# A change to a kernel

A Trainium2 kernel in Tile for eight cores. Each change is traced through the code before it is run; then its result is given, and at the end why.

## The inputs

From the reference program:

~~~python
D_MODEL = 1024
BATCH = 1
SEQ = 1024
DEPTH = 1
CHUNK = 64
MEM_LEN = 256
CONV_DIM = D_MODEL
CONV_WIDTH = 3
SB_HEADS = 16
SB_HEAD_DIM = 64
SB_DIM = SB_HEADS * SB_HEAD_DIM
SB_BLOCK = 128
X_HEADS = 4
X_HEAD_DIM = 256
X_DIM = X_HEADS * X_HEAD_DIM
N_BRANCH = 3
D_FF = 4 * D_MODEL
EPS = 1e-6
IN_SPLITS = [CONV_DIM, CONV_DIM, CONV_DIM, SB_DIM, SB_DIM, SB_DIM, X_DIM, N_BRANCH * D_MODEL]
IN_COLS = int(sum(IN_SPLITS))
kernel_name = "hybrid_conv_stickbreaking_memxattn_block"
_drawn_inputs = setup_float32
def setup_float32(seed: int = 0) -> dict:
    key = jax.random.key(0)
    ks = jax.random.split(key, 20)
    f32 = jnp.float32
    def nrm(k, shape, fan_in):
        return jax.random.normal(k, shape, f32) * (fan_in ** -0.5)
    def gain(k, shape):
        return 1.0 + 0.02 * jax.random.normal(k, shape, f32)
    L = DEPTH
    return {
        "x": jax.random.normal(ks[0], (BATCH, SEQ, D_MODEL), f32),
        "mem": jax.random.normal(ks[1], (BATCH, MEM_LEN, D_MODEL), f32),
        "g_mix": gain(ks[2], (L, D_MODEL)),
        "g_mem": gain(ks[3], (L, D_MODEL)),
        "w_in": nrm(ks[4], (L, D_MODEL, IN_COLS), D_MODEL),
        "conv_w": nrm(ks[5], (L, CONV_WIDTH, CONV_DIM), CONV_WIDTH),
        "w_conv_out": nrm(ks[6], (L, CONV_DIM, D_MODEL), CONV_DIM),
        "w_sb_out": nrm(ks[7], (L, SB_DIM, D_MODEL), SB_DIM),
        "q_norm_g": gain(ks[8], (L, X_HEAD_DIM)),
        "k_norm_g": gain(ks[9], (L, X_HEAD_DIM)),
        "w_mem_kv": nrm(ks[10], (L, D_MODEL, 2 * X_DIM), D_MODEL),
        "w_x_out": nrm(ks[11], (L, X_DIM, D_MODEL), X_DIM),
        "w_out": nrm(ks[12], (L, D_MODEL, D_MODEL), D_MODEL),
        "g_mlp": gain(ks[13], (L, D_MODEL)),
        "w_up": nrm(ks[14], (L, D_MODEL, D_FF), D_MODEL),
        "w_down": nrm(ks[15], (L, D_FF, D_MODEL), D_FF),
    }
def setup_float32(seed=0):
    import zlib
    import numpy as np
    out = dict(_drawn_inputs(seed))
    spreads = {}
    factors = {'g_mix': 2.896, 'g_mem': 8.0, 'q_norm_g': 8.0, 'k_norm_g': 8.0, 'g_mlp': 12.154}
    for name, (base, spread) in spreads.items():
        noise = np.random.default_rng([zlib.crc32(name.encode()), seed]).standard_normal(out[name].shape)
        drawn = base * np.exp(spread * noise) if base else spread * noise
        out[name] = __import__('jax').numpy.asarray(drawn.astype(out[name].dtype))
    for name, factor in factors.items():
        out[name] = (out[name] * factor).astype(out[name].dtype)
    return out
def setup_inputs():
    return {k: jnp.asarray(v).astype(jnp.bfloat16) for k, v in setup_float32(0).items()}
~~~

## The kernel

This version passes the check below.

~~~python
import concourse.bass as bass
import concourse.tile as tile
from concourse import mybir
from concourse.masks import make_identity
BF = mybir.dt.bfloat16
F16 = mybir.dt.float16
F32 = mybir.dt.float32
ACT = mybir.ActivationFunctionType
ALU = mybir.AluOpType
AX = mybir.AxisListType
GROUPS = [list(range(8))]
EPS = 1e-6
ZMAX = 44.0
NBIG = 15
NBIG2 = 3
FILL = [(1, 1), (1, 1), (1, 1), (1, 1), (1, 1), (1, 1)] + [(2, 1)] * 8
def input_shard_spec():
    eight = ("core_a", "core_b", "hbm")
    return {
        "w_mem_kv": (None, None, eight),
        "conv_w": (None, None, eight),
        "x": (None, eight, None),
    }
def kernel(tc, ins, outs):
    nc = tc.nc
    ENG = mybir.EngineType
    with tc.manual_schedule(engines={ENG.PE, ENG.Activation, ENG.DVE, ENG.Pool, ENG.SP}):
        _kernel(tc, nc, ins, outs)
def _kernel(tc, nc, ins, outs):
    x = ins["x"][0]
    mem = ins["mem"][0]
    w_in = ins["w_in"][0]
    out = outs[0][0]
    chain = []
    def after(d, first):
        tc.add_manual_dep(
            d.ins, first.ins.name,
            mybir.DependencyInfo(mybir.DependencyClass.Sync, mybir.DependencyReason.DATA),
            reason="pace the loads",
        )
    pace = [3]
    def load(depth=0, **dma):
        d = nc.sync.dma_start(**dma)
        depth = depth or pace[0]
        if len(chain) >= depth:
            after(d, chain[-depth])
        chain.append(d)
    with (
        tc.tile_pool(name="const", bufs=1) as const,
        tc.tile_pool(name="keep", bufs=1) as keep,
        tc.tile_pool(name="wbig", bufs=NBIG) as wbig,
    ):
        psum_cm = tc.tile_pool(name="psum", bufs=1, space=bass.MemoryType.PSUM)
        psum = psum_cm.__enter__()
        def ps(name, shape=(128, 512), dt=F32, tag="ps", bufs=3):
            return psum.tile(list(shape), dt, tag=tag, name=name, bufs=bufs)
        def slot(name, pool=wbig):
            return pool.tile([128, 4096], BF, tag="w", name=name)
        def whalf(t, src, h):
            src = src.rearrange("(k p) n -> p k n", p=128)
            v = t[:].rearrange("p (k n) -> p k n", k=4)
            for q in range(2):
                load(out=v[:, 2 * q : 2 * q + 2, :], in_=src[:, 4 * h + 2 * q : 4 * h + 2 * q + 2, :])
            return v
        def wdown(t, i, h):
            src = ins["w_down"][0][:, 256 * i : 256 * i + 256].rearrange("(k p) n -> p k n", p=128)
            v = t[:].rearrange("p (k n) -> p k n", k=16)
            for q in range(2):
                load(out=v[:, 8 * q : 8 * q + 8, :], in_=src[:, 16 * h + 8 * q : 16 * h + 8 * q + 8, :])
            return v
        kvall = slot("kvall")[:].rearrange("p (r f) -> p r f", r=8)
        wt = {}
        wt["w_x_out"] = [slot(f"w_x_out{h}") for h in range(2)]
        hT = [slot(f"hT{h}")[:].rearrange("p (r k t) -> p r k t", r=8, k=4) for h in range(2)]
        for nm in ("w_conv_out", "w_sb_out", "w_out"):
            wt[nm] = [slot(f"{nm}{h}") for h in range(2)]
        pa_cm = tc.tile_pool(name="pha", bufs=1)
        pa = pa_cm.__enter__()
        p0_cm = tc.tile_pool(name="p0", bufs=1)
        p0 = p0_cm.__enter__()
        warm = p0.tile([128, 512], BF, name="warm")
        nc.vector.memset(warm[:], 0.0)
        pwarm = ps("pwarm")
        def spin(n, cols=512):
            for _ in range(n):
                nc.tensor.matmul(pwarm[:, 0:cols], warm[:, 0:128], warm[:, 0:cols], start=True, stop=True)
        memt = [p0.tile([128, 1024], BF, name=f"memt{i}") for i in range(2)]
        nc.scalar.dma_start(out=memt[0][:], in_=mem[0:128, :])
        nc.scalar.preload_act_table_set("natural_log_exp_and_others")
        xown = p0.tile([128, 1024], BF, name="xown")
        load(out=xown[:], in_=x)
        vga = const.tile([16, 128], BF, name="vga")
        for i, nm in enumerate(("g_mix", "g_mem")):
            nc.sync.dma_start(out=vga[8 * i : 8 * i + 8, :], in_=ins[nm].rearrange("o (k p) -> (o k) p", p=128))
        load(out=memt[1][:], in_=mem[128:256, :])
        wkv = p0.tile([128, 8, 256], BF, name="wkv")
        load(out=wkv[:], in_=ins["w_mem_kv"][0].rearrange("(k p) n -> p k n", p=128))
        sp_id = nc.sync.partition_id()
        wg = {}
        def load_win(name, group, parts=1):
            t = pa.tile([128, 8, 128], BF, tag="win", name="w_" + name, bufs=7)
            n = 8 // parts
            for i in range(parts):
                load(
                    out=t[:, n * i : n * i + n],
                    in_=w_in[128 * n * i : 128 * n * i + 128 * n, bass.ds(sp_id * 128 + group * 1024, 128)].rearrange(
                        "(k p) n -> p k n", p=128
                    ),
                )
            wg[name] = t
        load_win("q", 3)
        load_win("k", 4, 2)
        k_loads = chain[-2:]
        load_win("v", 5)
        ident = const.tile([128, 128], BF, name="ident")
        make_identity(nc, ident[:])
        vec = const.tile([15, 128], BF, name="vec")
        epsc = const.tile([128, 1], F32, name="epsc")
        nc.vector.memset(epsc[:], EPS)
        onesb = const.tile([128, 1], BF, name="onesb")
        nc.vector.memset(onesb[:], 1.0)
        tri = const.tile([128, 128], F16, name="tri")
        ones = const.tile([128, 128], F16, name="ones")
        msk = const.tile([128, 128], F32, name="msk")
        nc.vector.memset(ones[:], -1.0)
        nc.vector.memset(msk[:], ZMAX)
        gmix = const.tile([128, 16], F32, name="gmix")
        vcol = const.tile([128, 15], F32, name="vcol")
        gqk = const.tile([128, 2], F32, name="gqk")
        def rstd_of(pool, ss, n, width, name):
            r = pool.tile([128, width], F32, tag="rstd", name=name, bufs=4)
            nc.scalar.activation(out=r[:], in_=ss, func=ACT.Ln, scale=1.0 / n, bias=epsc[:])
            nc.scalar.activation(out=r[:], in_=r[:], func=ACT.Exp, scale=-0.5)
            return r
        ox = keep.tile([128, 8, 128], BF, name="ox")
        xoT = keep.tile([128, 8, 128], BF, name="xoT")
        mg = keep.tile([128, 8, 128], F32, name="mg")
        names = ("h0", "h1", "kv", "q", "g2", "u", "g0", "g1", "s")
        recv = {n: keep.tile([128, 8, 128], BF, name="recv_" + n)[:] for n in names[3:]}
        recv["kv"] = kvall
        for h in range(2):
            recv[f"h{h}"] = hT[h].rearrange("p r k t -> p r (k t)")
        qT = pa.tile([128, 1024], BF, name="qT")
        kT = pa.tile([128, 1024], BF, name="kT")
        vt = pa.tile([128, 8, 128], BF, name="vt")
        pay = pa.tile([128, 512], BF, name="pay")
        cc_cm = tc.collective(
            replica_groups=GROUPS, shared_outs=[recv[n] for n in names], sems=len(names) + 1, stream="a"
        )
        cc = cc_cm.__enter__()
        nc.gpsimd.dma_start(out=vec[8:10, :], in_=ins["q_norm_g"].rearrange("o (k p) -> (o k) p", p=128))
        nc.gpsimd.dma_start(out=vec[10:12, :], in_=ins["k_norm_g"].rearrange("o (k p) -> (o k) p", p=128))
        nc.gpsimd.dma_start(out=vec[0:8, :], in_=ins["g_mlp"].rearrange("o (k p) -> (o k) p", p=128))
        nc.gpsimd.dma_start(out=vec[12:15, :], in_=ins["conv_w"][0])
        def exchange(n, src, **how):
            sem = cc.sems[names.index(n)]
            local = cc.sems[-1] if n in ("h0", "h1") else None
            inc = cc.remote_dma_broadcast_einops(recv[n], src, remote_sem=sem, local_sem=local, **how)
            cc.wait_inc(sem, inc, acquire=[recv[n]])
        def a2a(n, src):
            exchange(n, src[:], rearrange="R P S F -> S P R F")
        spin(12, 256)
        pga = ps("pga", (128, 16), BF)
        nc.tensor.transpose(pga[:], vga[:], ident[0:16, 0:16])
        def stats(src, ss):
            junk = p0.tile([128, 1024], BF, tag="junk", name="junk", bufs=1)
            nc.scalar.activation(out=junk[:], in_=src[:], func=ACT.Square, accum_out=ss)
        def transp(src, dst, g, ks=range(8), tag="z"):
            pt = ps("pt", (128, 8, 128), BF, tag=tag, bufs=2 if tag == "z" else 3)
            for i, k in enumerate(ks):
                nc.tensor.transpose(pt[:, i, :], src[:, k * 128 : k * 128 + 128], ident[:])
            n = len(ks)
            if g is None:
                nc.scalar.activation(out=dst, in_=pt[:, 0:n, :], func=ACT.Copy)
            else:
                return nc.vector.tensor_tensor(
                    out=dst, in0=pt[:, 0:n, :], in1=g.unsqueeze(2).to_broadcast([128, n, 128]), op=ALU.mult
                )
        memT = p0.tile([128, 8, 256], BF, name="memT")
        mss = p0.tile([128, 2], F32, name="mss")
        oss = p0.tile([128, 2], F32, name="oss")
        orst = p0.tile([128, 1], F32, name="orst")
        ajunk = p0.tile([128, 1024], BF, name="ajunk")
        cut = 640
        nc.scalar.activation(out=ajunk[:, 0:cut], in_=xown[:, 0:cut], func=ACT.Square, accum_out=oss[:, 0:1])
        nc.vector.scalar_tensor_tensor(
            out=ajunk[:, cut:1024], in0=xown[:, cut:1024], scalar=1.0, in1=xown[:, cut:1024],
            op0=ALU.mult, op1=ALU.mult, accum_out=oss[:, 1:2],
        )
        nc.vector.tensor_scalar(
            out=oss[:, 1:2], in0=oss[:, 1:2], scalar1=1.0 / 1024, scalar2=EPS, op0=ALU.mult, op1=ALU.add
        )
        nc.vector.tensor_copy(out=gmix[:], in_=pga[:])
        nc.scalar.activation(out=orst[:], in_=oss[:, 0:1], func=ACT.Ln, scale=1.0 / 1024, bias=oss[:, 1:2])
        nc.scalar.activation(out=orst[:], in_=orst[:], func=ACT.Exp, scale=-0.5)
        hn = [p0.tile([128, 512], BF, name=f"hn{h}") for h in range(2)]
        hown = p0.tile([128, 8, 128], BF, name="hown")
        spin(16, 64)
        for h in range(2):
            nc.vector.tensor_scalar(
                out=hn[h][:], in0=xown[:, 512 * h : 512 * h + 512], scalar1=orst[:], scalar2=None, op0=ALU.mult
            )
        for h in range(2):
            pt = ps("pt", (128, 4, 128), BF, tag="z", bufs=2)
            for k in range(4):
                nc.tensor.transpose(pt[:, k, :], hn[h][:, k * 128 : k * 128 + 128], ident[:])
            if h == 0:
                t = nc.vector.tensor_tensor(
                    out=hown[:, 0:4, :], in0=pt[:], in1=gmix[:, 0:4].unsqueeze(2).to_broadcast([128, 4, 128]),
                    op=ALU.mult,
                )
                after(k_loads[0], t)
                for i in range(2):
                    stats(memt[i], mss[:, i : i + 1])
            else:
                for k in range(4):
                    nc.scalar.activation(
                        out=hown[:, 4 + k, :], in_=pt[:, k, :], func=ACT.Copy, scale=gmix[:, 4 + k : 5 + k]
                    )
            exchange(
                f"h{h}", hown[:, 4 * h : 4 * h + 4, :].rearrange("p k t -> p (k t)"), repeat="R P F -> S P R F"
            )
        nc.gpsimd.affine_select(
            out=tri[:], in_=ones[:], compare_op=ALU.is_ge, fill=0.0, base=0,
            pattern=[[-1, 128]], channel_multiplier=1,
        )
        nc.gpsimd.affine_select(
            out=msk[:], in_=msk[:], compare_op=ALU.is_gt, fill=-30000.0, base=0,
            pattern=[[1, 128]], channel_multiplier=-1,
        )
        load_win("xq", 6)
        for nm, g in (("ch", 0), ("cb", 1), ("cc", 2), ("g2", 9), ("g0", 7)):
            load_win(nm, g)
        W = {}
        W["w_x_out"] = [whalf(wt["w_x_out"][h], ins["w_x_out"][0], h) for h in range(2)]
        load_win("g1", 8)
        for nm in ("w_conv_out", "w_sb_out", "w_out"):
            W[nm] = [whalf(wt[nm][h], ins[nm][0], h) for h in range(2)]
        def wup_half(i, h, pool=wbig):
            return whalf(slot(f"wup{i}_{h}", pool), ins["w_up"][0][:, i * 1024 : i * 1024 + 1024], h)
        pace[0] = 2
        wup = [[wup_half(i, h) for h in range(2)] for i in range(4)]
        wdn = [[wdown(slot("wdn0_0"), 0, 0)], [], [], []]
        for i in range(2):
            t = transp(memt[i], memT[:, :, i * 128 : i * 128 + 128], gmix[:, 8:16], tag="z" if i else "ps")
        after(k_loads[1], t)
        rm = rstd_of(p0, mss[:], 1024, 2, "rm")
        pk = ps("pk", (128, 2, 256))
        buf = p0.tile([128, 2, 512], BF, name="buf")
        kvf = p0.tile([128, 2, 256], F32, name="kvf")
        kss = p0.tile([128, 2], F32, name="kss")
        kj = p0.tile([128, 256], BF, name="kj")
        for i in range(2):
            for k in range(8):
                nc.tensor.matmul(
                    pk[:, i, :], memT[:, k, i * 128 : i * 128 + 128], wkv[:, k, :], start=(k == 0), stop=(k == 7)
                )
            if i == 0:
                transp(xown, xoT[:], None)
        pv = ps("pv", (128, 15), BF)
        nc.tensor.transpose(pv[:, 0:15], vec[:], ident[0:15, 0:15])
        nc.vector.tensor_copy(out=vcol[:], in_=pv[:, 0:15])
        nc.vector.scalar_tensor_tensor(
            out=gqk[:], in0=vcol[:, 8:10], scalar=1.0 / 16.0, in1=vcol[:, 10:12], op0=ALU.mult, op1=ALU.mult
        )
        for i in range(2):
            nc.vector.tensor_scalar(
                out=kvf[:, i, :], in0=pk[:, i, :], scalar1=rm[:, i : i + 1], scalar2=None, op0=ALU.mult
            )
            nc.scalar.activation(out=kj[:], in_=kvf[:, i, :], func=ACT.Square, accum_out=kss[:, i : i + 1])
        nc.gpsimd.tensor_copy(out=buf[:, 1, :], in_=kvf[:].rearrange("p a b -> p (a b)"))
        rk = rstd_of(p0, kss[:], 256, 2, "rk")
        kn = p0.tile([128, 2, 256], BF, name="kn")
        for i in range(2):
            nc.vector.tensor_scalar(
                out=kn[:, i, :], in0=kvf[:, i, :], scalar1=rk[:, i : i + 1], scalar2=None, op0=ALU.mult
            )
        dv_id = nc.vector.partition_id()
        def kv_tail():
            pkt = ps("pkt", (128, 2, 256), BF)
            for i in range(2):
                for d in range(2):
                    nc.tensor.transpose(pkt[:, d, i * 128 : i * 128 + 128], kn[:, i, d * 128 : d * 128 + 128], ident[:])
            for d in range(2):
                nc.vector.tensor_scalar(
                    out=buf[:, 0, d * 256 : d * 256 + 256], in0=pkt[:, d, :], scalar1=gqk[:, d : d + 1],
                    scalar2=None, op0=ALU.mult,
                )
            nc.vector.tensor_copy(
                out=pay[:], in_=buf[:].rearrange("p a b -> p (a b)")[:, bass.ds((dv_id // 4) * 512, 512)]
            )
            cc.wait_inc(
                cc.sems[-1], 2 * nc.gpsimd.remote_dma_broadcast_local_sem_inc, acquire_for_writing=[hown[:]],
                block_collective=True,
            )
            exchange("kv", pay[:], repeat="R P F -> S P R F")
        def proj(name, j, done, p=None):
            p = ps("p_" + name)[:] if p is None else p
            def part(a):
                for k in range(4):
                    nc.tensor.matmul(
                        p.rearrange("p (r t) -> p r t", r=4), wg[name][:, 4 * a + k, :],
                        hT[a][:, 4 * j : 4 * j + 4, k, :], start=(a + k == 0), stop=(a + k == 4),
                    )
            part(0)
            yield
            part(1)
            done(p)
            yield
        pq = ps("p_q", (128, 2, 512), tag="z", bufs=2)
        def q_proj(j):
            def q_done(p):
                if j == 1:
                    nc.scalar.activation(out=qT[:, 0:512], in_=pq[:, 0, :], func=ACT.Copy, scale=0.125)
                    nc.vector.tensor_scalar(
                        out=qT[:, 512:1024], in0=pq[:, 1, :], scalar1=0.125, scalar2=None, op0=ALU.mult
                    )
            yield from proj("q", j, q_done, pq[:, j, :])
        def k_proj(j):
            def k_done(p):
                nc.vector.tensor_copy(out=kT[:, j * 512 : j * 512 + 512], in_=p[:])
            yield from proj("k", j, k_done)
        def v_proj(j):
            move = (lambda o, i: nc.scalar.activation(out=o, in_=i, func=ACT.Copy)) if j == 0 else (
                lambda o, i: nc.vector.tensor_copy(out=o, in_=i))
            p = ps("p_v", (128, 4, 128))
            for i in range(4):
                tt = 4 * j + i
                for k in range(8):
                    nc.tensor.matmul(
                        p[:, i, :], hT[k // 4][:, tt, k % 4, :], wg["v"][:, k, :], start=(k == 0), stop=(k == 7)
                    )
                if i % 2:
                    if i == 3:
                        move(vt[:, 4 * j : 4 * j + 4, :], p[:])
                    yield
        def run(g, n=10**6):
            for _ in range(n):
                if next(g, 0) == 0:
                    return
        Q = [q_proj(j) for j in range(2)]
        K = [k_proj(j) for j in range(2)]
        for g in Q + K:
            run(g, 1)
        for g in Q:
            run(g)
        kv_tail()
        for g in K:
            run(g)
        run(v_proj(0))
        p0_cm.__exit__(None, None, None)
        p1_cm = tc.tile_pool(name="p1", bufs=1, reuse_waits="tile")
        p1 = p1_cm.__enter__()
        def snd(name):
            return p1.tile([128, 8, 128], BF, tag="snd", name=name, bufs=4)
        def half(t, j):
            return t[:, 4 * j : 4 * j + 4, :].rearrange("p a b -> p (a b)")
        soon = []
        def later(*steps):
            soon.append(list(steps))
        def tick():
            for steps in list(soon):
                steps.pop(0)()
                if not steps:
                    soon.remove(steps)
        def xq_work():
            qxT = snd("qxT")
            for j in range(2):
                def done(p, j=j):
                    nc.vector.tensor_copy(out=half(qxT, j), in_=p[:])
                yield from proj("xq", j, done)
            a2a("q", qxT)
        def conv_work():
            cp = p1.tile([128, 1026], BF, name="cp")
            nc.gpsimd.memset(cp[:, 0:2], 0.0)
            uT = snd("uT")
            for j in range(2):
                lo = j * 512
                ch = p1.tile([128, 512], F32, tag="cv", name="ch", bufs=3)
                acc = p1.tile([128, 512], F32, tag="cv", name="acc", bufs=3)
                def h_done(p):
                    nc.vector.tensor_copy(out=ch[:], in_=p[:])
                def b_done(p):
                    nc.vector.tensor_copy(out=half(uT, j), in_=p[:])
                def c_done(p):
                    own = cp[:, lo + 2 : lo + 514]
                    nc.vector.tensor_tensor(out=own, in0=p[:], in1=ch[:], op=ALU.mult)
                    nc.gpsimd.tensor_scalar(
                        out=acc[:], in0=own, scalar1=vcol[:, 14:15], scalar2=None, op0=ALU.mult
                    )
                def taps(j=j, lo=lo, acc=acc):
                    for w in (1, 0):
                        nc.vector.scalar_tensor_tensor(
                            out=acc[:], in0=cp[:, lo + w : lo + w + 512], scalar=vcol[:, 12 + w : 13 + w], in1=acc[:],
                            op0=ALU.mult, op1=ALU.add,
                        )
                    nc.vector.tensor_tensor(out=half(uT, j), in0=half(uT, j), in1=acc[:], op=ALU.mult)
                yield from proj("ch", j, h_done)
                yield from proj("cb", j, b_done)
                yield from proj("cc", j, c_done)
                later(lambda: None, taps, *([lambda: a2a("u", uT)] if j else []))
        def cross_work():
            qx = recv["q"]
            qsq = p1.tile([128, 8, 128], BF, tag="a", name="qsq", bufs=3)
            nc.gpsimd.tensor_tensor(out=qsq[:], in0=qx, in1=qx, op=ALU.mult)
            yield
            yield
            pss = ps("pss", (128, 4))
            for h in range(4):
                for d in range(2):
                    nc.tensor.matmul(pss[:, h : h + 1], qsq[:, 2 * h + d, :], onesb[:], start=(d == 0), stop=(d == 1))
            rq = rstd_of(p1, pss[:], 256, 4, "rq")
            mx = p1.tile([128, 4], F32, name="mx")
            den = p1.tile([128, 4], F32, name="den")
            nm = p1.tile([128, 4], F32, name="nm")
            pr = p1.tile([128, 4, 256], BF, name="pr")
            for hh in range(2):
                h2s = slice(2 * hh, 2 * hh + 2)
                p = ps("psc", (128, 2, 256))
                for i in range(2):
                    h = 2 * hh + i
                    for d in range(2):
                        nc.tensor.matmul(
                            p[:, i, :], qx[:, 2 * h + d, :], kvall[:, h, d * 256 : d * 256 + 256],
                            start=(d == 0), stop=(d == 1),
                        )
                nc.vector.tensor_reduce(out=mx[:, h2s], in_=p[:], axis=AX.X, op=ALU.max)
                nc.vector.scalar_tensor_tensor(
                    out=nm[:, h2s], in0=mx[:, h2s], scalar=-1.0, in1=rq[:, h2s], op0=ALU.mult, op1=ALU.mult
                )
                yield
                for i in range(2):
                    h = 2 * hh + i
                    nc.scalar.activation(
                        out=pr[:, h, :], in_=p[:, i, :], func=ACT.Exp, bias=nm[:, h : h + 1], scale=rq[:, h : h + 1],
                        accum_out=den[:, h : h + 1],
                    )
                yield
                yield
            rden = p1.tile([128, 4], F32, name="rden")
            nc.vector.reciprocal(out=rden[:], in_=den[:])
            for h in range(4):
                nc.gpsimd.tensor_scalar(
                    out=pr[:, h, :], in0=pr[:, h, :], scalar1=rden[:, h : h + 1], scalar2=None, op0=ALU.mult
                )
            yield
            yield
            yield
            ppt = ps("ppt", (128, 8, 128), BF)
            for h in range(4):
                for m in range(2):
                    nc.tensor.transpose(ppt[:, 2 * h + m, :], pr[:, h, m * 128 : m * 128 + 128], ident[:])
            prT = p1.tile([128, 8, 128], BF, name="prT")
            nc.vector.tensor_copy(out=prT[:], in_=ppt[:])
            yield
            yield
            for hf in range(2):
                p = ps("pox", (128, 4, 128))
                for c in range(4):
                    h, d = 2 * hf + c // 2, c % 2
                    for m in range(2):
                        nc.tensor.matmul(
                            p[:, c, :], kvall[:, 4 + h, m * 256 + d * 128 : m * 256 + d * 128 + 128],
                            prT[:, 2 * h + m, :], start=(m == 0), stop=(m == 1),
                        )
                nc.vector.tensor_copy(out=ox[:, 4 * hf : 4 * hf + 4, :], in_=p[:])
                yield
        def gate_work(n):
            gT = snd("gT" + n)
            for j in range(2):
                def done(p, j=j):
                    t = p1.tile([128, 512], F32, tag="cv", name="gf", bufs=3)
                    nc.vector.tensor_scalar(out=t[:], in0=p[:], scalar1=-ZMAX, scalar2=None, op0=ALU.max)
                    steps = [
                        lambda: nc.scalar.activation(out=t[:], in_=t[:], func=ACT.Exp, scale=-1.0),
                        lambda: nc.scalar.activation(out=t[:], in_=t[:], func=ACT.Ln, bias=1.0),
                        lambda: nc.scalar.activation(out=half(gT, j), in_=t[:], func=ACT.Exp, scale=-1.0),
                    ]
                    later(*steps, *([lambda: a2a(n, gT)] if j else []))
                yield from proj(n, j, done)
        def mm_T(w, rhs, tile, hf, ks, cs=range(4)):
            for c in cs:
                col = (4 * hf + c) * 128
                for k in ks:
                    nc.tensor.matmul(
                        tile[:, c, :], w[k // 4][:, k % 4, col : col + 128], rhs[:, k, :],
                        start=(k == 0 and c == 0), stop=(k == 7), skip_group_check=True,
                    )
        def branch(i, bank, pool):
            w, rhs, g = (("w_x_out", ox, "g2"), ("w_conv_out", recv["u"], "g0"), ("w_sb_out", recv["s"], "g1"))[i]
            for hf in range(2):
                p = bank("py")
                for c in (0, 2):
                    mm_T(W[w], rhs, p, hf, range(8), range(c, c + 2))
                    if c == 0:
                        yield
                hs = slice(4 * hf, 4 * hf + 4)
                if i == 0:
                    nc.vector.tensor_tensor(out=mg[:, hs, :], in0=p[:], in1=recv[g][:, hs, :], op=ALU.mult)
                else:
                    t = pool.tile([128, 4, 128], F32, tag="cv", name="mt", bufs=3)
                    nc.vector.tensor_tensor(out=t[:], in0=p[:], in1=recv[g][:, hs, :], op=ALU.mult)
                    nc.vector.tensor_tensor(
                        out=(mg if i == 1 else mgb)[:, hs, :], in0=t[:], in1=mg[:, hs, :], op=ALU.add
                    )
                yield
        def ps_bank(name):
            return ps(name, (128, 4, 128))
        oT = snd("oT")
        units = [(0, b) for b in (3, 2, 1, 0)] + [(1, b) for b in range(7, -1, -1)]
        st = {}
        acc_s = {0: None, 1: None}
        po = {}
        def s1(n):
            j, b = units[n]
            c0 = max(0, 128 * b - 512 * j)
            z = ps("z", (128, 2, 512), tag="z", bufs=2)
            for h in range(2):
                nc.tensor.matmul(
                    z[:, h, c0:512], kT[64 * h : 64 * h + 64, b * 128 : b * 128 + 128],
                    qT[64 * h : 64 * h + 64, j * 512 + c0 : j * 512 + 512],
                    start=True, stop=False, skip_group_check=True,
                )
            cc0 = c0
            if 128 * b >= 512 * j:
                zd = z[:, :, c0 : c0 + 128]
                nc.vector.tensor_tensor(
                    out=zd, in0=zd, in1=msk[:].unsqueeze(1).to_broadcast([128, 2, 128]), op=ALU.min
                )
                cc0 = c0 + 128
            if cc0 < 512:
                zr = z[:, :, cc0:512]
                nc.vector.tensor_scalar(out=zr, in0=zr, scalar1=ZMAX, scalar2=None, op0=ALU.min)
            e = p1.tile([128, 2, 512], F32, tag="e", name="e", bufs=1)
            nc.scalar.activation(out=e[:, :, c0:512], in_=z[:, :, c0:512], func=ACT.Exp)
            st[n] = (z, e, c0)
        def s1b(n):
            z, e, c0 = st[n]
            s = p1.tile([128, 2, 512], F16, tag="s", name="s", bufs=3)
            nc.scalar.activation(out=s[:, :, c0:512], in_=e[:, :, c0:512], func=ACT.Ln, bias=1.0)
            st[n] = (z, s, c0)
        def s2(n):
            j, b = units[n]
            z, s, c0 = st[n]
            prev = acc_s[j]
            for h in range(2):
                nc.tensor.matmul(
                    z[:, h, c0:512], tri[:], s[:, h, c0:512], start=False, stop=prev is None, skip_group_check=True
                )
            if prev is not None:
                old, o0 = prev
                for h in range(2):
                    nc.tensor.matmul(
                        z[:, h, o0:512], ones[:], old[:, h, o0:512], start=False, stop=True, skip_group_check=True
                    )
            if b > 0:
                if prev is None:
                    acc_s[j] = (s, c0)
                else:
                    new = p1.tile([128, 2, 512], F16, tag="sps", name="sps", bufs=2)
                    nc.vector.tensor_tensor(
                        out=new[:, :, o0:512], in0=old[:, :, o0:512], in1=s[:, :, o0:512], op=ALU.add
                    )
                    if c0 < o0:
                        nc.vector.tensor_copy(out=new[:, :, c0:o0], in_=s[:, :, c0:o0])
                    acc_s[j] = (new, c0)
            a = p1.tile([128, 2, 512], BF, tag="a", name="a", bufs=3)
            nc.scalar.activation(out=a[:, :, c0:512], in_=z[:, :, c0:512], func=ACT.Exp)
            st[n] = (a, c0)
        def s3(n):
            j, b = units[n]
            a, c0 = st.pop(n)
            first = j not in po
            if first:
                po[j] = ps("po", tag="o", bufs=1)
            for h in range(2):
                nc.tensor.matmul(
                    po[j][64 * h : 64 * h + 64, c0:512], vt[:, b, 64 * h : 64 * h + 64], a[:, h, c0:512],
                    start=first, stop=b == 0, skip_group_check=True,
                )
            if b == 0:
                nc.scalar.activation(out=half(oT, j), in_=po[j][:], func=ACT.Copy)
        def fillers():
            yield from v_proj(1)
            yield from xq_work()
            C = conv_work()
            X = cross_work()
            for i in range(6):
                if i == 3:
                    next(X)
                next(C)
                yield
            def rest():
                yield from C
                yield from gate_work("g2")
                yield from gate_work("g0")
                yield from gate_work("g1")
            R = rest()
            while next(X, 0) is None:
                next(R, 0)
                yield
            yield from branch(0, ps_bank, p1)
            yield from R
        def ticking(g):
            for _ in g:
                tick()
                yield
        F = ticking(fillers())
        N = len(units)
        for n in range(N + 2):
            if n < N:
                s1(n)
            run(F, FILL[n][0])
            if 1 <= n <= N:
                s2(n - 1)
            if n < N:
                s1b(n)
            run(F, FILL[n][1])
            if n >= 2:
                s3(n - 2)
        a2a("s", oT)
        run(F)
        run(ticking(branch(1, ps_bank, p1)))
        cc_cm.__exit__(None, None, None)
        p1_cm.__exit__(None, None, None)
        pa_cm.__exit__(None, None, None)
        psum_cm.__exit__(None, None, None)
        psum_cm = tc.tile_pool(name="psumb", bufs=1, space=bass.MemoryType.PSUM, reuse_waits="tile")
        psum = psum_cm.__enter__()
        with (
            tc.tile_pool(name="phb", bufs=1, reuse_waits="tile") as pb,
            tc.tile_pool(name="wbig2", bufs=NBIG2, reuse_waits="tile") as wbig2,
        ):
            pace[0] = 3
            order = [(0, 1), (1, 0), (1, 1), (2, 0), (2, 1), (3, 0), (3, 1)]
            for n, (i, h) in enumerate(order):
                wdn[i].append(wdown(slot(f"wdn{i}_{h}", wbig2 if n < NBIG2 else wbig), i, h))
            def bank(name):
                return ps(name, (128, 4, 128), tag="b", bufs=6)
            mgb = pb.tile([128, 8, 128], BF, name="mgb")
            run(branch(2, bank, pb))
            x2 = pb.tile([128, 8, 128], BF, name="x2")
            h2 = pb.tile([128, 8, 128], BF, name="h2")
            xsq = pb.tile([128, 8, 128], BF, name="xsq")
            xg = pb.tile([128, 8, 128], BF, name="xg")
            nc.vector.tensor_tensor(
                out=xg[:], in0=xoT[:], in1=vcol[:, 0:8].unsqueeze(2).to_broadcast([128, 8, 128]), op=ALU.mult
            )
            late = []
            def x2_done(p, hf):
                for c in range(4):
                    k = 4 * hf + c
                    nc.vector.scalar_tensor_tensor(
                        out=h2[:, k, :], in0=p[:, c, :], scalar=vcol[:, k : k + 1], in1=xg[:, k, :],
                        op0=ALU.mult, op1=ALU.add,
                    )
                late.append((p, hf))
            px = [bank("px0"), bank("px1")]
            for hf in range(2):
                mm_T(W["w_out"], mgb, px[hf], hf, range(4))
            for hf in range(2):
                mm_T(W["w_out"], mgb, px[hf], hf, range(4, 8))
                x2_done(px[hf], hf)
            for p, hf in late:
                hs = slice(4 * hf, 4 * hf + 4)
                nc.vector.tensor_tensor(out=x2[:, hs, :], in0=p[:], in1=xoT[:, hs, :], op=ALU.add)
            nc.gpsimd.tensor_tensor(out=xsq[:], in0=x2[:], in1=x2[:], op=ALU.mult)
            aT = pb.tile([128, 32, 128], BF, name="aT")
            def up_done(i):
                def done(p, hf):
                    r = pb.tile([128, 4, 128], F32, tag="relu", name="relu", bufs=2)
                    nc.scalar.activation(out=r[:], in_=p[:], func=ACT.Relu)
                    nc.vector.tensor_tensor(
                        out=aT[:, 8 * i + 4 * hf : 8 * i + 4 * hf + 4, :], in0=r[:], in1=p[:], op=ALU.mult
                    )
                return done
            pu = [bank("pu0"), bank("pu1")]
            for hf in range(2):
                mm_T(wup[0], h2, pu[hf], hf, range(4))
            for hf in range(2):
                mm_T(wup[0], h2, pu[hf], hf, range(4, 8))
                up_done(0)(pu[hf], hf)
            for i in range(1, 4):
                for hf in range(2):
                    p = bank("pu")
                    mm_T(wup[i], h2, p, hf, range(8))
                    up_done(i)(p, hf)
            pms = ps("pms", (128, 1), tag="t", bufs=2)
            for k in range(8):
                nc.tensor.matmul(pms[:], xsq[:, k, :], onesb[:], start=(k == 0), stop=(k == 7))
            r2 = pb.tile([128, 1], F32, name="r2")
            nc.vector.tensor_scalar(out=r2[:], in0=pms[:], scalar1=1.0 / 1024, scalar2=EPS, op0=ALU.mult, op1=ALU.add)
            m2 = pb.tile([128, 1], F32, name="m2")
            nc.vector.tensor_copy(out=m2[:], in_=r2[:])
            nc.vector.reciprocal(out=r2[:], in_=r2[:])
            x2t = pb.tile([128, 1024], BF, name="x2t")
            pxt = ps("px2t", (128, 8, 128), BF, tag="t", bufs=2)
            for k in range(8):
                nc.tensor.transpose(pxt[:, k, :], x2[:, k, :], ident[:])
            nc.vector.tensor_copy(out=x2t[:], in_=pxt[:].rearrange("p a b -> p (a b)"))
            x2s = pb.tile([128, 256], BF, name="x2s")
            nc.vector.tensor_scalar(out=x2s[:], in0=x2t[:, 768:1024], scalar1=m2[:], scalar2=None, op0=ALU.mult)
            ev = [slot(f"every{c}") for c in range(2)]
            every = [t[:].rearrange("p (c r f) -> p c r f", c=2, r=8) for t in ev]
            with tc.collective(replica_groups=GROUPS, shared_outs=[t[:] for t in ev], sems=10, stream="b") as oc:
                out_r = out.rearrange("(r p) f -> p r f", p=128)
                def send(c, g, mine, ts, part):
                    dst = every[g // 2][ts, g % 2, :, part]
                    inc = oc.remote_dma_broadcast_einops(
                        dst, mine, remote_sem=oc.sems[c], local_sem=oc.sems[9], repeat="R P F -> S P R F"
                    )
                    oc.wait_inc(oc.sems[c], inc, acquire=[dst])
                def store(eng, g, ts):
                    eng.dma_start(out=out_r[ts, :, 256 * g : 256 * g + 256], in_=every[g // 2][ts, g % 2])
                for c in range(2):
                    cs = slice(128 * c, 128 * c + 128)
                    p = ps("pdn", (128, 128), tag="b", bufs=6)
                    for k in range(32):
                        nc.tensor.matmul(
                            p[:], aT[:, k, :], wdn[0][k // 16][:, k % 16, cs], start=(k == 0), stop=(k == 31)
                        )
                    mine = pb.tile([128, 128], BF, tag=f"mine{c}", name="mine", bufs=1)
                    nc.vector.scalar_tensor_tensor(
                        out=mine[:], in0=p[:], scalar=r2[:], in1=x2t[:, cs], op0=ALU.mult, op1=ALU.add
                    )
                    send(c, 0, mine[:], slice(0, 128), cs)
                ready = 0, slice(0, 128)
                pieces = [(128 * (c % 2) // 2, 256 * (c // 2), 128) for c in range(2, 7)] + [(64, 768, 64), (64, 896, 64)]
                for c, (t0, c0, n) in enumerate(pieces, 2):
                    g, ts, part = c0 // 256, slice(t0, t0 + 64), slice(c0 % 256, c0 % 256 + 2 * n)
                    scaled = {6: 0, 8: 1}.get(c)
                    p = [ps("pdn", (128, n), tag="b", bufs=6)[64 * i : 64 * i + 64, :] for i in range(2)]
                    for k in range(32):
                        for i in range(2):
                            w0 = part.start + n * i
                            nc.tensor.matmul(
                                p[i], aT[:, k, ts], wdn[g][k // 16][:, k % 16, w0 : w0 + n],
                                start=(k == 0), stop=(k == 31 and i != scaled), skip_group_check=True,
                            )
                            if k == 31 and i == scaled:
                                nc.tensor.matmul(
                                    p[i], ident[:, ts], x2s[:, w0 : w0 + n],
                                    start=False, stop=True, skip_group_check=True,
                                )
                    mine = pb.tile([128, 2 * n], BF, tag=f"mine{c}", name="mine", bufs=1)
                    for i in range(2):
                        cs = slice(n * i, n * i + n)
                        if i == scaled:
                            nc.scalar.activation(out=mine[ts, cs], in_=p[i], func=ACT.Copy, scale=r2[ts])
                        else:
                            nc.vector.scalar_tensor_tensor(
                                out=mine[ts, cs], in0=p[i], scalar=r2[ts], in1=x2t[ts, c0 + n * i : c0 + n * i + n],
                                op0=ALU.mult, op1=ALU.add,
                            )
                    send(c, g, mine[ts], ts, part)
                    if ready != (g, ts):
                        store(nc.scalar if c < 7 else nc.sync, *ready)
                    ready = g, ts
                store(nc.sync, *ready)
                oc.wait_inc(
                    oc.sems[9], 9 * nc.gpsimd.remote_dma_broadcast_local_sem_inc, block_collective=True,
                )
        psum_cm.__exit__(None, None, None)
~~~

## The check

Each version is built for the chip and then run in the instruction-level simulator with its race detector on. The run must end, and the outputs must be finite and agree with the reference within bounds. A version can fail by a data race, a semaphore race, a deadlock, NaN or inf, wrong values, a read of memory that it has not written, or a refusal by the build. The simulator fills memory that was never written with NaN and refuses most reads of bytes that still belong to an earlier tile. Tile gives a tile its slot at its first write; tiles of one tag take their slots in the order in which the code first writes them, while other ready work may be reordered; a deadlock over slots is found when the kernel is built.

## Change 1, to the kernel above

~~~diff
--- before.py
+++ after.py
@@ -356,6 +356,7 @@
         def half(t, j):
             return t[:, 4 * j : 4 * j + 4, :].rearrange("p a b -> p (a b)")
         soon = []
+        gates = []
         def later(*steps):
             soon.append(list(steps))
         def tick():
@@ -363,6 +364,8 @@
                 steps.pop(0)()
                 if not steps:
                     soon.remove(steps)
+            if gates:
+                gates.pop(0)()
         def xq_work():
             qxT = snd("qxT")
             for j in range(2):
@@ -467,6 +470,10 @@
                 yield
         def gate_work(n):
             gT = snd("gT" + n)
+            def last(j, t):
+                nc.scalar.activation(out=half(gT, j), in_=t[:], func=ACT.Exp, scale=-1.0)
+                if j:
+                    a2a(n, gT)
             for j in range(2):
                 def done(p, j=j):
                     t = p1.tile([128, 512], F32, tag="cv", name="gf", bufs=3)
@@ -474,9 +481,9 @@
                     steps = [
                         lambda: nc.scalar.activation(out=t[:], in_=t[:], func=ACT.Exp, scale=-1.0),
                         lambda: nc.scalar.activation(out=t[:], in_=t[:], func=ACT.Ln, bias=1.0),
-                        lambda: nc.scalar.activation(out=half(gT, j), in_=t[:], func=ACT.Exp, scale=-1.0),
+                        lambda: last(j, t),
                     ]
-                    later(*steps, *([lambda: a2a(n, gT)] if j else []))
+                    gates.extend(steps)
                 yield from proj(n, j, done)
         def mm_T(w, rhs, tile, hf, ks, cs=range(4)):
             for c in cs:
@@ -620,6 +627,8 @@
                 s3(n - 2)
         a2a("s", oT)
         run(F)
+        while gates:
+            tick()
         run(ticking(branch(1, ps_bank, p1)))
         cc_cm.__exit__(None, None, None)
         p1_cm.__exit__(None, None, None)
~~~

### Trace

1. The diff, in order.
- `gates = []`: a second queue beside `soon`.
- `tick()`: after serving `soon`, it runs at most one `gates` step.
- `gate_work`: a helper `last(j, t)` holds the final Exp into `half(gT, j)` and, for j = 1, `a2a(n, gT)`. It touches tags `cv` (3 slots) and `snd` (4 slots), `recv["g2"/"g0"/"g1"]` and their semaphores.
- `steps[2]` becomes `lambda: last(j, t)`, and `gates.extend(steps)` replaces `later(...)`.
- After `run(F)`: `while gates: tick()`.
No shape, bank, index or semaphore number is altered.

2. Do the closures hold the right objects when they run late? `t` is a local of each `done` call, and `j` is bound by `def done(p, j=j)`. `gT`, `n` and `last` belong to one `gate_work` invocation, so three invocations give three sets. The late `last` therefore gets its own tile and half. `gates` is assigned in `_kernel` before `tick` first runs. Names close.

3. Count the filler steps, since one pop per tick must now serve three steps per `done`. Each yield of `fillers` is one tick. `v_proj(1)` gives steps 1-2 and `xq_work` steps 3-6. The six `next(C)` calls are steps 7-12, with the first `next(X)` at step 10. `cross_work` has 14 yields left (1 + 6 + 3 + 2 + 2), so the `while next(X, 0) is None` loop covers steps 13-26, advancing R once each time. R's first six advances are conv j = 1 (steps 13-18). The seventh (step 19) queues the last taps and runs part 0 of g2 j0.

4. Trips through `gates`, naming g2's tiles a, b, g0's c, d, and g1's e, f.
- Step 20: a queued, a1 runs. Step 21: a2.
- Step 22: b queued, a3 runs. Step 23: b1.
- Step 24: c queued, b2 runs. Step 25: b3 and `a2a("g2")`.
- Step 26: d queued, c1 runs; five steps are pending.
- Steps 27-30 are `branch(0)`'s four yields: c2, c3, d1, d2.
- Step 31: g1 j0 part 0, then d3 and `a2a("g0")`.
- Step 32: e queued, e1. Step 33: e2. Step 34: f queued, e3.
- Step 35: `fillers` ends without a yield, so no tick; f1-f3 remain.

5. Does `branch(0)` read `recv["g2"]` before its exchange is written? Its first read, `nc.vector.tensor_tensor(out=mg[:, hs, :], in0=p[:], in1=recv[g][:, hs, :], op=ALU.mult)`, is in step 28, after the second pair of columns. The exchange with its `cc.wait_inc(sem, inc, acquire=[recv[n]])` is written at step 25. In the old scheme b's four steps ran on ticks 22, 23, 24 and 25, so that exchange lands on the same tick. The read follows the acquire in program order, and Tile tracks it.

6. What of g0 and g1? g0's exchange moves from tick 29 to tick 31, and its only reader is `branch(1, ps_bank, p1)`, written after the flush. For g1, three steps remain when the main loop ends. `a2a("s", oT)` is written, `run(F)` finds an exhausted generator, then `while gates: tick()` runs f1, f2, and f3 with `a2a("g1")`. Each tick removes one, so three turns end it. `branch(2, bank, pb)`, the reader of g1, comes after the collective's exit. No exchange is lost, and g1's stands before `cc_cm.__exit__`.

7. Exchange order on the stream: q (step 7), u (step 21: later at 19, taps at 20), g2 (25), g0 (31), s, g1. Before the change g1's last steps ran inside `branch(1)`'s ticks, also after s, so the sequence is identical. Each name keeps its own `cc.sems[names.index(n)]`, and only h0/h1 use `cc.sems[-1]`. Two increments cannot meet one wait because of the delay.

8. Tag `cv`, three slots: could a later first write need a slot whose last reader is written behind it on a chain back to that write? First writes run ch0, acc0, ch1, acc1, a, b, c, d, e, f, mt0, mt1. Last uses: acc0 in taps at 14; ch1 at step 18; acc1 in taps at 20; a 22, b 25, c 28, d 31, e 34, f in the flush.
- a (20) follows acc0 (14); b (22) follows ch1 (18); c (24) follows acc1 (20).
- d (26) follows a (22); e (32) follows b (25); f (34) follows c (28).
- mt0 follows d (31), mt1 follows e (34), both in `branch(1)`.
Every predecessor's final access stands earlier in the code than the write that takes its slot. The growing backlog never holds four `cv` tiles, and no cycle forms.

9. Tag `snd`, four slots. First writes: qxT (step 4), uT (10), oT (`s3(3)` at the end of n = 5, after step 12), gTg2 at a3 (22), gTg0 at c3 (28, previously 26), gTg1 at e3 (34). gTg0 is fifth and takes qxT's slot, whose exchange is at step 7. gTg1 takes uT's slot, exchanged at 21. How the send's release is tied to its remote completion lies in the collective helper and is not printed. The order of writes against sends is unchanged, and the waits precede the reuse in the same direction.

10. Could the delayed work touch freed PSUM? `done` still reads `p` at once through the DVE max into `t`; the queued activations read only `t` and the queued send only `gT`, both in SBUF. Tag `ps` and its three banks see the same accesses. The engines also stay legal: Ln and Exp on ScalarE over SBUF fp32, with a bf16 SBUF output in `gT`.

11. Same-engine read after write: step 1 writes `t` in place, step 2 reads it, on ScalarE, now sometimes with other activations between. The Trainium skill says for VectorE that the DRAIN after every op does not make such a read safe; Tile places its semaphores from each tile's access history, and these remain ordinary tracked accesses on one tile in the same order. More distance adds no unordered pair.

12. Could `tick` in the flush run a stray `soon` entry? The last `later` call was at step 19 and its three steps ended at 21, so `soon` is empty. The ticks in `branch(1)` then find both lists empty.

13. Weighing: the riskiest access is `branch(0)`'s read of `recv["g2"]` at step 28, closed by `last` issuing `a2a(n, gT)` at step 25. The next is g1's leftover exchange, closed by `while gates: tick()`. Slot reuse stays ahead in both tags. The arithmetic is the same, only some gate steps are moved. The forecast is a pass.

Verdict before the run: it passes the check (chance of passing: 95 in 100).

### Result

The version passed the check.

## Why change 1 passed

A near version read memory that it had not written, or went out of bounds:

~~~text
concourse.bass_interp.WorkerFailure: Worker process crashed during simulation: 1 (exit code 1), 2 (exit code 1), 3 (exit code 1), 5 (exit code 1), 7 (exit code 1), 8 (exit code 1)
Worker 1 raised RuntimeError: Attempt to read data for sbuf tensor recv_g1_174 (id: 43) accessed memory that's uninitialized
(The other workers' errors are in this exception's `raised`, and on stderr.)
~~~

From that version to this one:

~~~diff
--- before.py
+++ after.py
@@ -471,4 +471,8 @@
         def gate_work(n):
             gT = snd("gT" + n)
+            def last(j, t):
+                nc.scalar.activation(out=half(gT, j), in_=t[:], func=ACT.Exp, scale=-1.0)
+                if j:
+                    a2a(n, gT)
             for j in range(2):
                 def done(p, j=j):
@@ -478,9 +482,7 @@
                         lambda: nc.scalar.activation(out=t[:], in_=t[:], func=ACT.Exp, scale=-1.0),
                         lambda: nc.scalar.activation(out=t[:], in_=t[:], func=ACT.Ln, bias=1.0),
-                        lambda: nc.scalar.activation(out=half(gT, j), in_=t[:], func=ACT.Exp, scale=-1.0),
+                        lambda: last(j, t),
                     ]
                     gates.extend(steps)
-                    if j:
-                        gates.append(lambda: a2a(n, gT))
                 yield from proj(n, j, done)
         def mm_T(w, rhs, tile, hf, ks, cs=range(4)):
@@ -626,4 +628,6 @@
         a2a("s", oT)
         run(F)
+        while gates:
+            tick()
         run(ticking(branch(1, ps_bank, p1)))
         cc_cm.__exit__(None, None, None)
~~~

The change could most easily have broken at the last gate's exchange, `a2a("g1")`. It is only a queued step, and `tick()` takes one step of `gates` per tick. The fillers yield 34 times; the last six `gates` steps of g1 are queued at ticks 32 and 34, so f1, f2 and f3 are still pending at the end. `while gates: tick()` empties the list before `branch(1)` and before `cc_cm.__exit__`, and `last` sends on j = 1.

The near version appended the send as a separate step, giving seven steps per gate and 21 in all. Pops at ticks 20 to 34 are 15, so six remain: e2, e3, f1, f2, f3 and the send. `ticking(branch(1, ps_bank, p1))` ticks four times, leaving f3 and `a2a("g1")` never issued. `branch(2, bank, pb)` then reads `recv["g1"]`, which matches "recv_g1_174 ... uninitialized"; the message does not name the reader, but `branch(2, bank, pb)` is the only code that reads that buffer.

The deciding rule comes from the code: a deferred closure emits nothing unless something pops it. By count, either edit alone would suffice: folding the send leaves three steps for four ticks, and the flush drains six. Neither was run alone.

On a chip. No chip run of this version is shown, and a pass in the simulator leaves that open.

The trace in hindsight. Step 6 decided it: three g1 steps remain, and `while gates: tick()` drains them; steps 3 and 4 recount correctly. One false step: step 7 says "only h0/h1 use `cc.sems[-1]`", but `kv_tail` also waits on it with `cc.wait_inc(`; only the increments come from h0 and h1. Step 9 rested on the collective helper's lines, which are not printed, and said so; the pass settles its doubt over `snd` reuse for the simulator only. Step 13 ranks the g2 read above the g1 exchange, while the near version failed on g1.

To carry over. When deferred steps move to a queue that pops one per tick, count steps queued against ticks left, and check that every step, above all one that issues an exchange, is popped before its reader.
